# A change to a kernel

A Trainium2 kernel in raw Bass. Each change is traced through the code before it is run; then its result is given, and at the end why.

## The inputs

From the reference program:

~~~python
D_MODEL = 1024
BATCH = 1
SEQ = 512
DEPTH = 2
GRID_W = 64
CTX_LEN = 256
EPS = 1e-6
N_MOD = 6
HY_WIDTH = 512
HY_ORDER = 2
HY_BANDS = 16
HY_EMB = 1 + 2 * HY_BANDS
HY_FFN = 64
SHORT_K = 3
HY_FAST_DECAY = 0.3
HY_SLOW_DECAY = 1.5
HY_TARGET = 1e-2
MLA_HEADS = 8
QK_NOPE = 64
QK_ROPE = 32
V_DIM = 64
Q_LORA = 384
KV_LORA = 256
ROPE_PAIRS = QK_ROPE // 4
ROPE_BASE = 10000.0
ATTN_SCALE = (QK_NOPE + QK_ROPE) ** -0.5
Q_BLOCK = 128
N_GROUPS = 8
EXP_PER_GROUP = 8
N_EXPERTS = N_GROUPS * EXP_PER_GROUP
TOP_K = 2
D_EXPERT = 256
MOE_BLOCK = 128
HY_COLS = (HY_ORDER + 1) * HY_WIDTH
MLA_END = HY_COLS + Q_LORA + KV_LORA + QK_ROPE
IN_COLS = MLA_END + 2 * D_MODEL
kernel_name = "hyena_mla_hier_moe_dit_trunk"
~~~

The reference program's inputs, by name, type and shape:

~~~text
x: float32 [1, 512, 1024]
c: float32 [1, 1024]
ctx: float32 [1, 256, 1024]
c_ctx: float32 [1024]
w_ada: float32 [2, 1024, 6144]
b_ada: float32 [2, 6144]
norm1_g: float32 [2, 1024]
w_in: float32 [2, 1024, 4256]
q_norm_g: float32 [2, 384]
kv_norm_g: float32 [2, 256]
w_uq: float32 [2, 384, 768]
w_ukv: float32 [2, 256, 1024]
sc_w: float32 [2, 3, 1536]
sc_b: float32 [2, 1536]
flt_w1: float32 [2, 33, 64]
flt_b1: float32 [2, 64]
flt_freq: float32 [2, 64]
flt_w2: float32 [2, 64, 64]
flt_b2: float32 [2, 64]
flt_w3: float32 [2, 64, 2048]
flt_bias: float32 [2, 2, 512]
w_hy_o: float32 [2, 512, 1024]
w_mla_o: float32 [2, 512, 1024]
w_out: float32 [2, 1024, 1024]
norm2_g: float32 [2, 1024]
w_router_g: float32 [2, 1024, 8]
b_router_g: float32 [2, 8]
w_router_e: float32 [2, 1024, 64]
b_router_e: float32 [2, 64]
w_gate_e: float32 [2, 64, 1024, 256]
w_up_e: float32 [2, 64, 1024, 256]
w_down_e: float32 [2, 64, 256, 1024]
final_g: float32 [1024]
~~~

## The kernel

This version passes the check below. Parts that the changes do not touch are left out, as marked.

~~~python
import itertools
import math
from contextlib import ExitStack, contextmanager
import concourse.bass as bass
from concourse import mybir
import numpy as np
F32 = mybir.dt.float32
I32 = mybir.dt.int32
ACT = mybir.ActivationFunctionType
ALU = mybir.AluOpType
AX = mybir.AxisListType
P = 128
D = 1024
KC = D // P
SEQ, CTX = 512, 256
TOK = SEQ + CTX
XT, CT = SEQ // P, CTX // P
TT = TOK // P
# ... lines 19 to 38 left out
NE = NG * EG
# ... lines 40 to 42 left out
RU = 6
# ... lines 44 to 117 left out
    def __init__(self, eng, sem, start=0):
        self.eng, self.sem, self.n = eng, sem, start
# ... lines 120 to 128 left out
def keep_warm(nc, m, bank, n):
    for _ in range(n):
        nc.tensor.matmul(m.ps[:, bank, 0:P], m.ident[:], m.ident[:], start=True, stop=True)
# ... lines 132 to 145 left out
def prepare_stage(nc, m, a, consts, dram, rows_l, rows_g):
# ... lines 147 to 180 left out
    with stage(nc, "prep", sems, bufs) as (block, s):
        loaded, h_out = [s[f"ada{k}_in"] for k in range(RING)], m.transfers_out
        taps_of, f, out, ss, rn = s["g"], s["f"], s["out"], s["ss"], s["rn"]
        angle, turns = (out[:, i].rearrange("p a b n -> p (a b n)")[:, 0:TOK] for i in range(2))
# ... lines 185 to 458 left out
        def _(dve):
# ... lines 460 to 551 left out
            x, kk = angle, turns
# ... lines 553 to 664 left out
BLEND_SIGNALS = ["g_in", *(f"y{j}_in" for j in range(TT)), "weights_spread", "sum_done", "gain_done", "added", "sq_done", "chain", "root_done", "scaled",
                 "tr_done", "evac_a", "evac_v", "out_done", "out_stored"]
ACT_CHUNKS = 4
def blend(nc, m, l, a, dram, s, homes, streams, out):
    work = [(t, at // P + j) for t, at, n in streams for j in range(n // P)]
    NT = len(work)
# ... lines 671 to 674 left out
    def total(j):
        return m.ps[:, 2 * j:2 * j + 2].rearrange("p b n -> p (b n)") if final else m.resid[:, work[j][1]]
    def early_loads(sp):
        if not final:
            sp.wait_ge(s["down_done"], NE - RU + 2)
# ... lines 680 to 687 left out
    def sync(sp):
        sp.wait_ge(s["late_done"], 1)
        for j, (t, tile) in enumerate(work):
# ... lines 691 to 698 left out
    def gpsimd(pool):
        for j, (t, tile) in enumerate(work):
            for k in range(2):
                nc.gpsimd.tensor_scalar(spread[:, j, k], m.ident[:], m.weight[:, k, tile:tile + 1], None, ALU.mult).then_inc(s["weights_spread"], 1)
    def residual(pe, j):
        for half in range(2):
            nc.tensor.matmul(m.ps[:, 2 * j + half], m.ident[:], m.resid[:, work[j][1], half * 512:(half + 1) * 512], start=True, stop=False)
    def upper_residuals(pe):
        pe.wait_ge(s["yb"], NE)
        pe.wait_ge(s["ht_evac"], NE)
        for j in range(NT // 2, NT):
            residual(pe, j)
    def tensor(pe):
# ... lines 712 to 733 left out
        if not final:
            keep_warm(nc, m, 7, 36)
        for j in range(NT + 2):
            if j < NT:
                sums(j)
            elif not final:
                keep_warm(nc, m, (j - NT) % 2, 12)
            if j >= 2 and not final:
                turn(j - 2)
    def scalar(act):
# ... lines 744 to 754 left out
        def scale(j):
# ... lines 756 to 758 left out
            nc.scalar.mul(scaled[:, j % 2], m.resid[:, work[j][1]], r[:, j:j + 1]).then_inc(s["scaled"], 1)
        def keep(j):
            t, tile = work[j]
# ... lines 762 to 781 left out
    def vector(dve):
# ... lines 783 to 789 left out
        def gate(j):
# ... lines 791 to 793 left out
            nc.vector.tensor_tensor(gated[:, j % 2], m.ps[:, 2 * (j % 2):2 * (j % 2) + 2].rearrange("p b n -> p (b n)"), g[:, work[j][0]],
                                    ALU.mult).then_inc(s["gain_done"], 1)
        def add(j):
            dve.wait_ge(s["gain_done"], j + 1)
            resid = m.resid[:, work[j][1]]
            nc.vector.tensor_tensor(resid, resid, gated[:, j % 2], ALU.add).then_inc(s["added"], 1)
        def keep(j):
            t, tile = work[j]
# ... lines 802 to 835 left out
def hyena_in_stage(nc, m, l, w_in, streams, early, then):
# ... lines 837 to 844 left out
    with stage(nc, f"hyin{l}", ["t1_done", "t2_done", "t3_done", "t4_done", "s1_done", "s2_done", "s3_done", "s4_done",
# ... lines 846 to 882 left out
        def _(pe):
            def product(bank, lhs, rhs):
                for k in range(KH):
                    ins = nc.tensor.matmul(m.ps[:, bank, 0:H], lhs[:, k], rhs[:, k], start=k == 0, stop=k == KH - 1)
                return ins
# ... lines 888 to 898 left out
            for i in range(NP):
# ... lines 900 to 903 left out
                product(B1, a11, u11).then_inc(s["p1_done"], 1)
                before(pe, "c11_done", i)
                product(B2, a12, u21).then_inc(s["p2_done"], 1)
                pe.wait_ge(s["s4_done"], i + 1)
                before(pe, "c12_done", i)
                product(B3, s4, u22).then_inc(s["p3_done"], 1)
# ... lines 910 to 912 left out
                product(B6, s2, t2).then_inc(s["p6_done"], 1)
# ... lines 914 to 919 left out
                product(B5, s1, t1).then_inc(s["p5_done"], 1)
# ... lines 921 to 923 left out
                product(B1, s3, t3).then_inc(s["p7_done"], 1)
                pe.wait_ge(s["t4_done"], 1)
                before(pe, "c21_done", i)
                product(B4, a22, t4).then_inc(s["p4_done"], 1)
                if turned:
                    transposes(2 * i - 1)
            keep_warm(nc, m, 4, 16)
# ... lines 931 to 1038 left out
def conv_stage(nc, m, l, streams, consts, dram, early, w_in, latent):
# ... lines 1040 to 1051 left out
    chunks = XT // 2
    bufs += [("other", [P, chunks, 2 * HALF]), ("z", [P, 2, chunks, 2, HALF]), ("t", [P, 2, chunks, 2, HALF]),
             ("u", [P, 2, chunks, 2, HALF]), ("y", [P, 2, 2, chunks, 2, HALF]), ("wkr", [P, KC, 2 * ROPE])]
# ... lines 1055 to 1283 left out
def qkv_stage(nc, m, l, w_in, w_ukv, consts, streams_q, latent, values, then):
    both = spans(True)
    tiles_of = [sum(n for _, _, n in streams_q) // P, TT]
    turns = [(k, j) for k in (1, 0) for j in range(tiles_of[k])]
    order = (*range(QC, QC + KVC), *range(QC))
    wv, wv_in = values
    with stage(nc, f"qkv{l}", ["rope_in", "turned", "sq_done",
# ... lines 1291 to 1309 left out
        def _(pe):
# ... lines 1311 to 1318 left out
            def rows(k):
                for n, (kind, j) in enumerate(turns):
# ... lines 1321 to 1342 left out
        def _(dve):
            link = Chain(dve, s["dve"])
            def diagonals(turn, k):
# ... lines 1346 to 1350 left out
                for n, (kind, j) in enumerate(turns):
# ... lines 1352 to 1381 left out
def attention_stage(nc, m, l, a, streams_q, early, values_w, then):
# ... lines 1383 to 1405 left out
    with stage(nc, f"attn{l}", ["swapped", "key_copied", "v_done", "v_evac", "proj_done", "rot_done", "proj_act", "rotated",
# ... lines 1407 to 1589 left out
        def _(dve):
# ... lines 1591 to 1617 left out
            def output(g):
                i, at, k0, nk, past = groups[g]
                dve.wait_ge(s["pv_done"], g + 1)
                nc.vector.tensor_copy(m.ya[:, i, at:at + GQ], m.ps[:, 6, 0:GQ]).then_inc(s["o_done"], 1)
# ... lines 1622 to 1645 left out
def merge_stage(nc, m, l, a, streams, early, then):
# ... lines 1647 to 1649 left out
    X, Y, Z, W = range(4)
    u = m.u
    u11, u12, u21, u22 = (u[:, k * KH:(k + 1) * KH, n * H:(n + 1) * H] for k in range(2) for n in range(2))
    with stage(nc, f"merge{l}", ["t1_done", "t2_done", "t3_done", "t4_done", "s1_done", "s2_done", "s3_done", "s4_done",
# ... lines 1654 to 1672 left out
        def _(pool):
# ... lines 1674 to 1682 left out
            def mix(c):
                pool.wait_ge(s["prod_done"], c + 1)
                g = gates(c)
                nc.gpsimd.tensor_tensor(m.mix[:, c, 0:n_tok].rearrange("p (h n) -> p h n", h=2), g[:, 0:2], g[:, 2:4], ALU.add).then_inc(s["mix_done"], 1)
            weight_sums(0)
            weight_sums(1)
            for c in range(KC):
                mix(c)
# ... lines 1691 to 1693 left out
        def _(pe):
            def product(bank, lhs, rhs):
                for k in range(KH):
                    ins = nc.tensor.matmul(m.ps[:, bank, 0:H], lhs[:, k], rhs[:, k], start=k == 0, stop=k == KH - 1)
                return ins
            def gate_products(c):
# ... lines 1700 to 1702 left out
                product(X, a11, u11).then_inc(s["p1_done"], 1)
# ... lines 1704 to 1708 left out
                product(Y, s2, t2).then_inc(s["p6_done"], 1)
# ... lines 1710 to 1714 left out
                product(Z, s1, t1).then_inc(s["p5_done"], 1)
                pe.wait_ge(s["p1_kept"], c + 1)
                product(X, a12, u21).then_inc(s["p2_done"], 1)
# ... lines 1718 to 1721 left out
                product(Y, s3, t3).then_inc(s["p7_done"], 1)
                pe.wait_ge(s["s4_done"], c + 1)
                pe.wait_ge(s["p5_kept"], c + 1)
                product(Z, s4, u22).then_inc(s["p3_done"], 1)
# ... lines 1726 to 1729 left out
                product(W, a22, t4).then_inc(s["p4_done"], 1)
            def branches(c):
                if c >= 1:
                    pe.wait_ge(s["prod_done"], c)
                for k, z in ((2 * KC, m.yh), (2 * KC + HC, m.ya)):
                    for h in range(2):
                        last = product(4 + (2 if z is m.ya else 0) + h, w[:, c % 2, k:k + HC], z[:, :, h * H:(h + 1) * H])
# ... lines 1737 to 1808 left out
def out_stage(nc, m, l, dram, streams, early, picks, first_rows, gathered, router_loads, then, freed):
    work = [(t, at // P + j) for t, at, n in streams for j in range(n // P)]
    NT, NS = len(work), len(streams)
# ... lines 1812 to 1817 left out
    with stage(nc, f"out{l}", ["gates_in", "rows_in", "mm_done", "prod_done", "added", "sq_done", "var_done", "root_done", "r_done", "gained", "utok_done", "u_out", "zeroed", "rows_kept",
                               "spread", "const_done", "const_kept", "gains_kept", "tr_done", "ut_done", "lg_done", "lg_evac", "both_done", "total_done", "rank_done",
                               "slots_done", "listed", "soft_ready", "exps", "weighed", "dve"],
               [("gap", [P, 8]), ("ut", [P, KC, P]), ("g", [P, NS, 3, D]), ("t", [P, HALF]), ("sq", [P, HALF]), ("utok", [P, D]),
                ("ss", [P, NT, 2]), ("var", [P, NT]), ("tmp", [P, NT]), ("r", [P, NT]), ("const", [P, NS, 2, R]),
                *([("wr_c", [P, KC, R])] if NS > 1 else []), ("lgb", [P, R]), ("lg", [P, R]), ("c", [P, NG]), ("row", [P, 8]),
                ("hot_g", [P, 2, NG]), ("picked", [P, NG]), ("soft", [P, 2, NE]), ("hot", [P, 2, EG]), ("val", [P, EG]), ("e", [P, NG]), ("ex", [P, 2, 2]), ("turn", [P, NG]),
                ("big", [P, 2, NE]), ("both", [P, NE]), ("before", [P, 2, NE]), ("slot", [P, 2, SLOTS]), ("tag", [P, 2, NE]),
                ("late", [SLOTS, NE]), ("table", [P, NT])]) as (block, s):
        wrg = [wr] + ([s["wr_c"]] if NS > 1 else [])
        spread = [s["ut"][:], s["utok"][:].rearrange("p (c q) -> p c q", q=P)]
        CONST = P
        def cols(half):
            return slice(half * HALF, (half + 1) * HALF)
        @block.sync
        def _(sp):
            sp.wait_ge(m.mod_rows, 16 * (DEPTH + 1))
            router_loads(sp)
            for k, of in ((0, lambda t: mod_row(dram, l, t, 2)), (1, lambda t: gain_row(dram, l, t, 1)), (2, lambda t: mod_row(dram, l, t, 3))):
                for t in range(NS):
# ... lines 1838 to 1859 stand in the diff
                for t in range(NS):
                    for c in range(KC):
                        last = nc.tensor.matmul(m.ps[:, 6, CONST + t * R:CONST + (t + 1) * R], spread[t][:, c], wr[:, c], start=c == 0, stop=c == KC - 1)
                last.then_inc(s["const_done"], 1)
            def turn(j, half):
                tile = work[j][1]
                pe.wait_ge(s["added"], 2 * j + half + 1)
                if j >= 1:
                    pe.wait_ge(s["ut_done"], 2 * (j - 1) + half + 1)
                for c in range(KC // 2):
                    at = half * HALF + c * P
                    last = nc.tensor.transpose(m.ps[:, 4 + half, c * P:(c + 1) * P], m.resid[:, tile, at:at + P], m.ident[:])
                last.then_inc(s["tr_done"], 1)
            def logits(j):
                pe.wait_ge(s["gains_kept"], 1)
                pe.wait_ge(s["ut_done"], 2 * j + 2)
                if j >= 1:
                    pe.wait_ge(s["lg_evac"], j)
                for c in range(KC):
                    last = nc.tensor.matmul(m.ps[:, 6, 0:R], s["ut"][:, c], wrg[work[j][0]][:, c], start=c == 0, stop=c == KC - 1)
                last.then_inc(s["lg_done"], 1)
            def rank(j):
                pe.wait_ge(s["both_done"], j + 1)
                if j >= 1:
                    pe.wait_ge(s["slots_done"], j)
                nc.tensor.matmul(m.ps[:, 2 * (j % 2) + 1, 0:NE], m.ones[:], s["before"][:, j % 2], start=True, stop=False)
                nc.tensor.matmul(m.ps[:, 2 * (j % 2) + 1, 0:NE], triu[:], s["both"][:], start=False, stop=True).then_inc(s["rank_done"], 1)
            def lists(j):
                pe.wait_ge(s["slots_done"], j + 1)
                for k in range(2):
                    last = nc.tensor.matmul(m.ps[0:SLOTS, 7, 0:NE], s["slot"][:, k], s["tag"][:, k],
# ... lines 1891 to 1900 stand in the diff
                product(j, 1)
                if j == 0:
                    constants()
                else:
                    rank(j - 1)
            pe.wait_ge(s["prod_done"], 2 * (NT - 1))
            turn(NT - 1, 0)
            keep_warm(nc, m, 0, 2)
            turn(NT - 1, 1)
            keep_warm(nc, m, 0, 3)
            logits(NT - 1)
            lists(NT - 2)
            keep_warm(nc, m, 0, 16)
            rank(NT - 1)
            pe.wait_ge(s["total_done"], 1)
            nc.tensor.matmul(m.ps[:, 5, 0:NE], m.ones[:], s["before"][:, NT % 2], start=True, stop=True).then_inc(s["rank_done"], 1)
            keep_warm(nc, m, 0, 2)
            lists(NT - 1)
            keep_warm(nc, m, 0, 8)
        @block.scalar
        def _(act):
            def square(j, half):
# ... lines 1923 to 1925 left out
                nc.scalar.activation(s["sq"][:], m.resid[:, work[j][1], cols(half)], ACT.Square, scale=1.0 / 32,
# ... lines 1927 to 1938 left out
            def store(j):
                tile = work[j][1]
# ... lines 1941 to 1977 left out
        def _(dve):
            link = Chain(dve, s["dve"])
            def over(ap, *shape):
# ... lines 1981 to 1983 left out
            def gate(j, half):
                t, tile = work[j]
                done = 2 * j + half
                dve.wait_ge(s["mm_done"], done + 1)
# ... lines 1988 to 1999 left out
            def gained(j, half):
                t, tile = work[j]
                if j >= 1:
                    dve.wait_ge(s["u_out"], 16 * j)
                else:
                    dve.wait_ge(s["const_done"], 1)
                    dve.wait_ge(s["rows_in"], 32 * NS)
                dve.wait_ge(s["added"], 2 * j + half + 1)
                nc.vector.tensor_tensor(s["utok"][:, cols(half)], m.resid[:, tile, cols(half)], s["g"][:, t, 1, cols(half)], ALU.mult).then_inc(s["gained"], 1)
            def rows(j):
                dve.wait_ge(s["gained"], 2 * j + 2)
                nc.vector.scalar_tensor_tensor(s["utok"][:], s["utok"][:], s["r"][:, j:j + 1], s["g"][:, work[j][0], 2], ALU.mult, ALU.add).then_inc(s["utok_done"], 1)
            def constants():
# ... lines 2013 to 2019 left out
                for t in reversed(range(NS)):
                    last = nc.vector.tensor_tensor(wrg[t][:], wr[:], over(m.gain[:, l, t, 1, :, None], KC, R), ALU.mult)
# ... lines 2022 to 2027 left out
            def selection(j):
                t, tile = work[j]
# ... lines 2030 to 2035 left out
                link(nc.vector.tensor_tensor(big, by_group, over(hot_g[:, :, None], NG, EG), ALU.mult))
# ... lines 2037 to 2040 left out
                link(nc.vector.tensor_tensor(sel[:, :, j].rearrange("p k (g j) -> p k g j", g=NG), over(hot_g[:, None, :, None], 2, NG, EG),
                                             over(s["hot"][:, :, None, :], 2, NG, EG), ALU.mult))
                nc.vector.tensor_tensor(s["both"][:], sel[:, 0, j], sel[:, 1, j], ALU.add).then_inc(s["both_done"], 1)
                dve.wait_ge(s["both_done"], j + 1)
                link_total = nc.vector.tensor_tensor(s["before"][:, (j + 1) % 2], s["before"][:, j % 2], s["both"][:], ALU.add)
# ... lines 2046 to 2053 left out
                nc.vector.tensor_tensor(s["tag"][:], sel[:, :, j], over(first[:, 0:TT + 1:TT, None], 2, NE), ALU.mult)
            def weights_begun(j):
                t = work[j][0]
# ... lines 2057 to 2062 left out
                link(nc.vector.tensor_tensor(s["soft"][:], sel[:, :, j], over(s["lg"][:, None, NG:R], 2, NE), ALU.mult))
# ... lines 2064 to 2068 left out
                dve.wait_ge(s["exps"], j + 1)
                link(nc.vector.tensor_tensor(s["picked"][:], s["e"][:], s["hot_g"][:, j % 2], ALU.mult))
                link(nc.vector.tensor_reduce(row(6), s["picked"][:], axis=AX.X, op=ALU.add))
                link(nc.vector.tensor_tensor(row(7), row(4), row(5), ALU.mult))
                link(nc.vector.reciprocal(row(7), row(7)))
                link(nc.vector.tensor_tensor(row(7), row(7), row(6), ALU.mult))
                nc.vector.tensor_scalar_mul(m.weight[:, :, j], s["ex"][:, 1], row(7)).then_inc(s["weighed"], 1)
            def ranked(j):
                dve.wait_ge(s["rank_done"], j + 1)
                link(nc.vector.tensor_tensor(s["big"][:], sel[:, :, j], over(m.ps[:, 2 * (j % 2) + 1, None, 0:NE], 2, NE), ALU.mult))
                link(nc.vector.tensor_reduce(pos[:, :, j], s["big"][:], axis=AX.X, op=ALU.add))
                if j >= 1:
                    dve.wait_ge(s["listed"], j)
                nc.vector.tensor_tensor(s["slot"][:], over(iota[:, None, 0:SLOTS], 2, SLOTS), over(pos[:, :, j:j + 1], 2, SLOTS),
                                        ALU.is_equal).then_inc(s["slots_done"], 1)
            for t in range(NS):
                nc.vector.tensor_copy(spread[t], over(m.mod[:, l, t, 3 * KC:4 * KC, None], KC, P)).then_inc(s["spread"], 1)
            by_turn = s["before"][:, 0].rearrange("p (e k) -> p k e", k=2)
            nc.vector.memset(by_turn[:, 0], 0.0)
            link(nc.vector.memset(by_turn[:, 1], SHIFT / P))
            dve.wait_ge(s["gates_in"], 16 * NS)
# ... lines 2090 to 2099 stand in the diff
                else:
                    constants()
                    gained(j, 0)
                gained(j, 1)
                if 1 <= j < NT - 1:
                    weights(j - 1)
                root(j)
                rows(j)
            selection(NT - 1)
            weights(NT - 2)
            ranked(NT - 1)
            dve.wait_ge(s["rank_done"], NT + 1)
            nc.vector.tensor_copy(cnt[:], m.ps[:, 5, 0:NE])
            weights_begun(NT - 1)
            dve.wait_ge(s["listed"], NT)
            listed = m.ps[0:SLOTS, 7, 0:NE]
            link(nc.vector.tensor_scalar(s["late"][:], listed, -float(TOK), -float(TOK), ALU.is_ge, ALU.mult))
            nc.vector.scalar_tensor_tensor(m.rows[0:SLOTS, 0:NE], listed, float(NO_ROW), s["late"][:], ALU.add, ALU.add)
            nc.vector.tensor_scalar_add(m.table[0:SLOTS, 0:NE], listed, float(NO_ROW)).then_inc(s["rows_kept"], 1)
            weights_ready(NT - 1)
# ... lines 2120 to 2122 left out
def chip_memory(nc, ctx):
    def sb(name, shape, dtype=F32):
        return ctx.enter_context(nc.sbuf_tensor(name, shape, dtype))
# ... lines 2126 to 2138 left out
    m.over = sb("over", [P, 1 + overflow_blocks(TOK)], I32)
    m.ps = ctx.enter_context(nc.psum_tensor("ps", [P, 8, 512], F32))
    return m
def mixers(nc, m, l, a, consts, dram, late, begun):
    last = l == DEPTH - 1
    streams = spans(not last)
    def buffer(scope, name, shape):
        return scope.enter_context(nc.sbuf_tensor(f"{name}{l}", shape, F32))
    def signals(name, n):
        return [nc.alloc_semaphore(f"{name}{l}_{k}") for k in range(n)]
    with ExitStack() as whole, ExitStack() as until_qkv, ExitStack() as until_conv:
# ... lines 2150 to 2161 left out
        with ExitStack() as part:
# ... lines 2163 to 2171 left out
            latent = {"w": until_qkv.enter_context(nc.sbuf_tensor(f"w_qkv{l}", [P, KC, QL + KVL], F32, side="right")),
                      "kv": until_qkv.enter_context(nc.sbuf_tensor(f"raw_kv{l}", [P, KVC, TOK], F32, side="right")),
# ... lines 2174 to 2176 left out
        m.ya = buffer(whole, "ya", [P, HC, TOK])
# ... lines 2178 to 2195 left out
        m.mix = late.enter_context(nc.sbuf_tensor(f"mix{l}", [P, KC, TOK], F32, side="right"))
# ... lines 2197 to 2239 left out
                                    start=c == 0, stop=c == 1)
    return last
def strided_transposes(nc, ps, src, n, ident):
    for c in range(n):
        last = nc.tensor.transpose(ps[:, c * SLOTS:(c + 1) * SLOTS], src.rearrange("p (q c) -> p c q", c=n)[:, c], ident[0:SLOTS, 0:SLOTS])
    return last
def load_gate_up(eng, a, l, e, w, sem):
    for k, name in enumerate(("w_gate_e", "w_up_e")):
        eng.dma_start(gate_up_part(w)[:, k], a[name][l, bass.ds(e, 1)].rearrange("o (p c) n -> p (o c) n", p=P)).then_inc(sem, 16)
def load_down(eng, a, l, e, w, sem):
    eng.dma_start(down_part(w), a["w_down_e"][l, bass.ds(e, 1)].rearrange("o (p c) n -> p (o c) n", p=P)).then_inc(sem, 16)
def load_expert(eng, a, l, e, w, gu_sem, down_sem):
    load_gate_up(eng, a, l, e, w, gu_sem)
    load_down(eng, a, l, e, w, down_sem)
def moe_stage(nc, m, l, a, dram, ring, homes, streams, picks, first_loads, first_rows, out):
    slots, gu_in, down_in = ring
    wgu, wd = [gate_up_part(w) for w in slots], [down_part(w) for w in slots]
    n_tok = sum(n for _, _, n in streams)
    NT = n_tok // P
    NOV = overflow_blocks(n_tok)
# ... lines 2260 to 2266 stand in the diff
    if n_tok < TOK:
        below, above = below + above, []
    at = -(-nc.sbuf_base // 32) * 32
    for _, shape in below:
        at += -(-4 * math.prod(shape[1:]) // 32) * 32
    assert at == xg_at
    bufs = [*below, ("first_xg", [P, D]), *above,
            ("ob", [P, 2, NT]), ("at", [P, 2, NT]), ("oe", [P, NOV]),
            ("late", [SLOTS, NOV]), ("xg", [SLOTS, GR - 1, D]), ("xt", [P, 2, KC, SLOTS]), ("gated", [P, 2, DE]), ("ht", [P, 2, 2, SLOTS]),
            ("rows_out", [P, 2, D])] + ([("row_gate", [P, 512])] if gated_rows else [])
    with stage(nc, f"moe{l}", sems, bufs) as (block, s):
        late = late_experts(nc, m, l, a, dram, s, ring, first_xg, n_tok, gated_rows)
        joined = blend(nc, m, l, a, dram, s, homes, streams, out)
        gathered, scattered = [first_gathered, s["g1"], s["g2"]], [s["s0"], s["s1"]]
        xg, xt, ht, y = [first_xg, *(s["xg"][:, k] for k in range(GR - 1))], s["xt"], s["ht"], s["rows_out"][0:SLOTS]
        h, sg = s["gated"][0:SLOTS], s["gated"]
        scratch = s["rows_out"][:].rearrange("p b n -> p (b n)")
        big = scratch[:, 0:2 * NT * NE].rearrange("p (k t e) -> p k t e", k=2, t=NT)
        cmp = scratch[:, 0:NOV * NE].rearrange("p (o e) -> p o e", o=NOV)
# ... lines 2286 to 2294 stand in the diff
                for b in range(RU):
                    body(i * RU + b, b, i)
            for b in range(NE % RU):
                body(NE // RU * RU + b, b, NE // RU)
        def inner(j):
            return not isinstance(j, int)
        @block.sync
        def _(sp):
            def next_gate_up(j, b):
                wait(sp, s["gu_done"], j - (RU - 1))
                load_gate_up(sp, a, l, j, slots[b], gu_in[b])
            def next_down(j, b):
                wait(sp, s["down_done"], j - (RU - 1))
                load_down(sp, a, l, j, slots[b], down_in[b])
            first_loads(sp)
            if gated_rows:
                for half in range(2):
                    sp.dma_start(s["row_gate"][half * SLOTS:(half + 1) * SLOTS],
                                 dram["mod"][l, 0, 5, half * 512:(half + 1) * 512].partition_broadcast(SLOTS)).then_inc(s["row_gate_in"], 16)
            next_gate_up(RU, 0)
            with sp.Fori(1, NE // RU) as i:
                for b in range(1, RU + 1):
                    next_gate_up(i * RU + b, b % RU)
                    next_down(i * RU + b - 1, b - 1)
            for j in range(NE // RU * RU + 1, NE):
                next_gate_up(j, j % RU)
                next_down(j - 1, (j - 1) % RU)
            next_down(NE - 1, (NE - 1) % RU)
# ... lines 2323 to 2326 left out
        def _(pool):
# ... lines 2328 to 2336 left out
            def scatter(j):
                pool.wait_ge(s["ya"], j + 1)
                pool.wait_ge(s["yb"], j + 1)
# ... lines 2340 to 2350 left out
        def _(pe):
            def x_transposes(j, b, r):
                wait(pe, gathered[b % GR], r * (RU // GR * 16) + (b // GR * 16 + 16))
                wait(pe, s["x_evac"], j - 1)
                pe.sem_inc(s["turns"], 1)
                strided_transposes(nc, m.ps[:, 2 + b % 2], xg[b % GR], KC, m.ident).then_inc(s["xt_done"], 1)
            def down(j, b, landed):
                wait(pe, down_in[b], landed)
                wait(pe, s["ht_evac"], j + 1)
                wait(pe, s["ya"], j - 1)
                wait(pe, s["yb"], j - 1)
                down_both(nc, m.ps[:, 5 + b % 2], ht[:, b % 2], wd[b]).then_inc(s["down_done"], 1)
            def body(j, b, r):
                wait(pe, gu_in[b], r * 32 + 32)
                wait(pe, s["x_evac"], j + 1)
                wait(pe, s["h_done"], j - 1)
                gate_up(nc, m.ps[:, b % 2], xt[:, b % 2], wgu[b]).then_inc(s["gu_done"], 1)
                if inner(j) or j + 1 < NE:
                    x_transposes(j + 1, (b + 1) % RU, r + (b + 1) // RU)
                if inner(j) or j >= 1:
                    down(j - 1, (b - 1) % RU, r * 16 + (16 if b else 0))
                wait(pe, s["h_done"], j + 1)
                wait(pe, s["ht_evac"], j)
                pe.sem_inc(s["turns"], 1)
                strided_transposes(nc, m.ps[:, 4], h[:, b % 2], 2, m.ident).then_inc(s["ht_done"], 1)
            def late_lists():
                pe.wait_ge(s["late_slots"], 1)
                for k in range(2):
                    for j in range(NT):
# ... lines 2380 to 2386 stand in the diff
            if gated_rows:
                joined.upper_residuals(pe)
            late.tensor(pe)
            joined.tensor(pe)
        def copy_y(eng, sem, copy, half):
            def run(j, b):
                wait(eng, s["down_done"], j + 1)
                if inner(j):
                    eng.wait_ge(scattered[b % 2], (j - (b % 2)) * 8)
                else:
                    wait(eng, scattered[b % 2], 16 * (j // 2))
                copy(y[:, b % 2, half * 512:(half + 1) * 512], m.ps[half * SLOTS:(half + 1) * SLOTS, 5 + b % 2]).then_inc(sem, 1)
            return run
        @block.scalar
        def _(act):
            def copy(out, in_):
                return nc.scalar.activation(out, in_, ACT.Copy)
            y_half = (lambda j, b: None) if gated_rows else copy_y(act, s["ya"], copy, 0)
            def x_copy(j, b):
                wait(act, s["xt_done"], j + 1)
                wait(act, s["gu_done"], j - 1)
                copy(xt[:, b % 2], m.ps[:, 2 + b % 2].rearrange("p (c q) -> p c q", c=KC)).then_inc(s["x_evac"], 1)
            def body(j, b, r):
                wait(act, s["gu_done"], j + 1)
                wait(act, s["h_done"], j - 1)
# ... lines 2412 to 2417 stand in the diff
            rounds(act, body)
            y_half(NE - 1, (NE - 1) % RU)
            late.scalar(act)
            joined.scalar(act)
        @block.vector
        def _(dve):
            def gated(half):
                return lambda out, in_: nc.vector.tensor_tensor(out, in_, s["row_gate"][half * SLOTS:(half + 1) * SLOTS], ALU.mult)
            if gated_rows:
                first_half, second_half = copy_y(dve, s["ya"], gated(0), 0), copy_y(dve, s["yb"], gated(1), 1)
                def y_half(j, b):
                    first_half(j, b)
                    second_half(j, b)
            else:
                y_half = copy_y(dve, s["yb"], nc.vector.tensor_copy, 1)
            def body(j, b, r):
                wait(dve, s["silu_done"], j + 1)
                wait(dve, s["ht_done"], j - 1)
                nc.vector.tensor_tensor(h[:, b % 2], m.ps[SLOTS:2 * SLOTS, b % 2, 0:DE], sg[SLOTS:2 * SLOTS, b % 2],
                                        ALU.mult).then_inc(s["h_done"], 1)
                if inner(j) or j >= 1:
                    y_half(j - 1, (b - 1) % RU)
                wait(dve, s["ht_done"], j + 1)
                wait(dve, s["down_done"], j - 1)
                nc.vector.tensor_copy(ht[:, b % 2], m.ps[:, 4, 0:2 * SLOTS].rearrange("p (c q) -> p c q", c=2)).then_inc(s["ht_evac"], 1)
            def over(ap, *shape):
                return ap.broadcast_to([P, *shape])
            def late_slots():
                link = Chain(dve, s["dve"])
                link(nc.vector.tensor_scalar(s["late_base"][:], cnt[:], 1.0 / SLOTS, -0.5 - 0.5 / SLOTS, ALU.mult, ALU.add))
                link(nc.vector.tensor_scalar(s["late_base"][:], s["late_base"][:], 0.0, ROUND, ALU.max, ALU.add))
                link(nc.vector.tensor_scalar_sub(s["late_base"][:], s["late_base"][:], ROUND))
                link(nc.vector.tensor_tensor_scan(s["incl"][:], m.ones[:, 0:NE], s["late_base"][:], 0.0, ALU.mult, ALU.add))
                link(nc.vector.tensor_tensor(s["late_base"][:], s["incl"][:], s["late_base"][:], ALU.subtract))
                for k in range(2):
                    last = nc.vector.tensor_tensor(big[:, k], sel[:, k, 0:NT], over(s["late_base"][:, None, :], NT, NE), ALU.mult)
                link(last)
                link(nc.vector.tensor_reduce(s["ob"][:], big, axis=AX.X, op=ALU.add))
                link(nc.vector.tensor_scalar(s["q"][:], pos[:, :, 0:NT], 1.0 / SLOTS, -0.5 + 0.5 / SLOTS, ALU.mult, ALU.add))
                link(nc.vector.tensor_scalar_add(s["q"][:], s["q"][:], ROUND))
                link(nc.vector.tensor_scalar_sub(s["q"][:], s["q"][:], ROUND))
                link(nc.vector.scalar_tensor_tensor(s["at"][:], s["q"][:], -float(SLOTS), pos[:, :, 0:NT], ALU.mult, ALU.add))
                link(nc.vector.tensor_tensor(s["ob"][:], s["ob"][:], s["q"][:], ALU.add))
                link(nc.vector.tensor_scalar(s["q"][:], s["q"][:], 1.0, None, ALU.is_ge))
                link(nc.vector.tensor_tensor(s["ob"][:], s["ob"][:], s["q"][:], ALU.mult))
                link(nc.vector.tensor_scalar_sub(s["ob"][:], s["ob"][:], 1.0))
                rows = iota[:, 90:90 + 2 * TT].rearrange("p (k t) -> p k t", k=2)[:, :, 0:NT]
                for k in range(2):
                    nc.vector.tensor_tensor(s["slot"][:, k], over(iota[:, None, 0:SLOTS], NT, SLOTS), over(s["at"][:, k, :, None], NT, SLOTS), ALU.is_equal)
                    last = nc.vector.tensor_tensor(s["tag"][:, k], over(iota[:, None, 64:64 + NOV], NT, NOV), over(s["ob"][:, k, :, None], NT, NOV), ALU.is_equal)
                link(last)
                for k in range(2):
                    last = nc.vector.tensor_tensor(s["tag"][:, k], s["tag"][:, k], over(rows[:, k, :, None], NT, NOV), ALU.mult)
                last.then_inc(s["late_slots"], 1)
                link(nc.vector.tensor_tensor(cmp, over(s["incl"][:, None, :], NOV, NE),
                                             over(iota[:, 64:64 + NOV][:, :, None], NOV, NE), ALU.is_le))
# ... lines 2474 to 2480 stand in the diff
                dve.wait_ge(s["late_table"], 1)
# ... lines 2482 to 2491 stand in the diff
LATE_LINKS = 19
LATE_LINKS = 19
LATE_SIGNALS = ["late_w_in", "late_idx", "late_g_in", "late_sc_out", "late_pe", "late_x", "late_silu", "late_h", "late_ht", "late_y", "late_block",
                "late_done"]
def late_experts(nc, m, l, a, dram, s, ring, first_xg, n_tok, gated_rows):
    NOV = overflow_blocks(n_tok)
    w = ring[0][0]
    wgu, wd = gate_up_part(w), down_part(w)
    xg, xt, h, sg, ht, y = first_xg, s["xt"][:, 0], s["gated"][0:SLOTS, 0], s["gated"][:, 0], s["ht"][:, 0], s["rows_out"][0:SLOTS, 0]
    row, idx = m.rows[0:SLOTS, 0:1], m.table[0:SLOTS, 0:1]
    lanes = Memory()
    def blocks(eng, n, body):
        with eng.If(n > 0):
            with eng.Fori(0, NOV) as i:
                with eng.If(i < n):
                    body(i)
    def count(eng):
        return eng.value_load(m.over[0:1, 0:1], min_val=0, max_val=NOV)
    def sync(sp):
        sp.sem_inc(s["late_pe"], 4)
        def body(i):
            e = sp.value_load(m.over[0:1, bass.ds(i + 1, 1)], min_val=0, max_val=NE - 1)
# ... lines 2514 to 2516 left out
        blocks(sp, count(sp), body)
    def gpsimd(pool, scattered):
        def body(i):
            pool.wait_ge(s["late_idx"], i + 1)
            pool.sem_inc(s["turns"], 1)
# ... lines 2522 to 2524 left out
            pool.sem_inc(s["turns"], 1)
# ... lines 2526 to 2533 left out
        blocks(pool, n, body)
        pool.sem_inc(s["late_done"], 1)
    def tensor(pe):
        def body(i):
            pe.wait_ge(s["late_g_in"], i * 16 + 16)
            pe.sem_inc(s["turns"], 1)
# ... lines 2540 to 2544 left out
            pe.sem_inc(s["turns"], 1)
# ... lines 2546 to 2548 left out
        blocks(pe, count(pe), body)
    def scalar(act):
        def body(i):
            act.wait_ge(s["late_pe"], i * 4 + 6)
            nc.scalar.activation(sg[SLOTS:2 * SLOTS], m.ps[0:SLOTS, 1, 0:DE], ACT.Silu).then_inc(s["late_silu"], 1)
        blocks(act, count(act), body)
    def vector(dve):
        def body(i):
# ... lines 2557 to 2573 left out
        blocks(dve, count(dve), body)
    lanes.sync, lanes.gpsimd, lanes.tensor, lanes.scalar, lanes.vector = sync, gpsimd, tensor, scalar, vector
    return lanes
EARLY_EXPERTS, FREED_EXPERTS = 3, 4
# ... lines 2578 to 2594 left out
def experts(nc, m, l, a, consts, dram, late, top, out_early, out):
    streams = spans(l < DEPTH - 1)
    n_tok = sum(n for _, _, n in streams)
    with ExitStack() as whole:
        base = -(-nc.sbuf_base // 32) * 32
        gu_in = [nc.alloc_semaphore(f"expert_gu{l}_{b}") for b in range(RU)]
        down_in = [nc.alloc_semaphore(f"expert_down{l}_{b}") for b in range(RU)]
        slots, slot_at = [None] * RU, [None] * RU
# ... lines 2603 to 2605 left out
            home = whole.enter_context(nc.sbuf_tensor(f"w{l}_{b}", [P, SLOT], F32, side=side))[:]
            slots[b] = home if slots[b] is None else slots[b]
            if side == "right":
                slot_at[b] = nc.sbuf_top
        def first_round(sp, of):
            for b in of:
                load_expert(sp, a, l, b, slots[b], gu_in[b], down_in[b])
        for b in range(EARLY_EXPERTS):
            ring_buffer(b, "left")
        m.rows = whole.enter_context(nc.sbuf_tensor(f"rows{l}", [P, NE + overflow_blocks(TOK)], I32))
        picks = {name: whole.enter_context(nc.sbuf_tensor(f"pick_{name}{l}", shape, F32))
                 for name, shape in (("sel", [P, 2, n_tok // P, NE]), ("pos", [P, 2, TT]), ("cnt", [P, NE]), ("iota", [P, IOTA_COLS]))}
        picks["router_in"] = nc.alloc_semaphore(f"router_in{l}")
        with ExitStack() as until_moe:
            for name, shape in (("wr", [P, KC, NG + NE]), ("bias", [P, NG + NE]), ("triu", [P, P])):
                picks[name] = until_moe.enter_context(nc.sbuf_tensor(f"pick_{name}{l}", shape, F32))
            for b in range(FREED_EXPERTS, RU):
                slot_at[b] = top - (RU - b) * SLOT * 4
                slots[b] = nc.alloc_sbuf_tensor_at(f"early_w{l}_{b}", [P, SLOT], F32, offset=slot_at[b])[:]
            xg_at = -(-nc.sbuf_base // 32) * 32 + 32
# ... lines 2626 to 2632 stand in the diff
                at = slot_at[b]
                ring_buffer(b, "right")
                assert at in (None, slot_at[b])
        homes = blend_homes(nc, l, slot_at, base, top, out is not None)
        moe_stage(nc, m, l, a, dram, (slots, gu_in, down_in), homes, streams, picks, lambda sp: first_round(sp, range(EARLY_EXPERTS, FREED_EXPERTS)), (xg_at, xg, gathered), out)
    return None if out is not None else {"at": (base, top), **{name: homes[name] for name in ("u", "w_hy", "w_hy_in")}}
def trunk(nc, a, consts, out):
    ended_signals.clear()
    with ExitStack() as ctx:
        m = chip_memory(nc, ctx)
        dram = {"u": nc.dram_tensor("rows_in", [TOK, D], F32).ap(), "y": nc.dram_tensor("rows_out", [A_ALL, D], F32).ap(),
                "mod": nc.dram_tensor("mod_rows", [DEPTH, 2, N_MOD, D], F32).ap(), "gain": nc.dram_tensor("gain_rows", [DEPTH, 2, 2, D], F32).ap(),
                "h": [[nc.dram_tensor(f"transfer{l}_{t}", [2, P, 2, (SEQ, CTX)[t] // P // 2, 2, HW], F32).ap() for t in range(2)]
                      for l in range(DEPTH)]}
        prepare_stage(nc, m, a, consts, dram, *table_rows(a))
        begun = None
        for l in range(DEPTH):
            with ExitStack() as late:
                top = nc.sbuf_top
                out_early = mixers(nc, m, l, a, consts, dram, late, begun)
# ... lines 2653 to 2673 left out
~~~

## The check

Each version is built for the chip and then run in the instruction-level simulator with its race detector on. The run must end, and the outputs must be finite and agree with the reference within bounds. A version can fail by a data race, a semaphore race, a deadlock, NaN or inf, wrong values, a read of memory that it has not written, or a refusal by the build. The simulator fills memory that was never written with NaN and refuses most reads of bytes that still belong to an earlier tile. The race detector takes semaphore waits and drains, with what follows from them, as order. Queue order serves between TensorE's matmuls and transposes, except in the row-tile case below; on another engine it does not order a compute instruction's write after an earlier compute instruction's read, whatever the distance. It also counts as data races, when nothing orders them, two engines on one PSUM bank and 32-partition quadrant, reads included; two matmuls from different row tiles of one tiling mode into one bank and quadrant; and two Pool instructions in which different Q7 cores both read or both write the same 16 partitions, the cores being counted from each operand's start partition. A wait on an engine's compute instruction covers its earlier compute instructions. Most reads of SBUF or PSUM bytes last written under another tensor's name are refused, padding included.

## Change 1, to the kernel above

~~~diff
--- before.py
+++ after.py
@@ -1838,22 +1838,27 @@
                     sp.dma_start(s["g"][:, t, k], of(t)).then_inc(s["rows_in" if k else "gates_in"], 16)
             then(sp)
             sp.wait_ge(s["mm_done"], 2 * NT)
-            freed(sp)
+            freed(sp, 0)
             sp.wait_ge(s["u_out"], 16 * NT)
+            freed(sp, 1)
         @block.tensor
         def _(pe):
-            def product(j, half):
+            def product(j, half, chunks=range(KC)):
+                if chunks[0] == 0:
+                    product_wait(j, half)
+                tile = work[j][1]
+                for c in chunks:
+                    last = nc.tensor.matmul(m.ps[:, 2 * (j % 2) + half], m.mix[:, c, tile * P:(tile + 1) * P], w[:, half, c],
+                                            start=c == 0, stop=c == KC - 1)
+                if chunks[-1] == KC - 1:
+                    last.then_inc(s["mm_done"], 1)
+            def product_wait(j, half):
                 if j == 0:
                     pe.wait_ge(loaded[half], 16)
                 if j >= 2:
                     pe.wait_ge(s["prod_done"], 2 * (j - 2) + half + 1)
                     if half:
                         pe.wait_ge(s["slots_done"], j - 1)
-                tile = work[j][1]
-                for c in range(KC):
-                    last = nc.tensor.matmul(m.ps[:, 2 * (j % 2) + half], m.mix[:, c, tile * P:(tile + 1) * P], w[:, half, c],
-                                            start=c == 0, stop=c == KC - 1)
-                last.then_inc(s["mm_done"], 1)
             def constants():
                 pe.wait_ge(picks["router_in"], ROUTER_LOADS * 16)
                 pe.wait_ge(s["spread"], NS)
@@ -1891,10 +1896,12 @@
                                             start=j == 0 and k == 0, stop=j == NT - 1 and k == 1)
                 last.then_inc(s["listed"], 1)
             for j in range(NT):
-                product(j, 0)
+                product(j, 0, range(KC // 2))
                 if j >= 1:
                     turn(j - 1, 0)
                     turn(j - 1, 1)
+                product(j, 0, range(KC // 2, KC))
+                if j >= 1:
                     logits(j - 1)
                 if j >= 2:
                     lists(j - 2)
@@ -2090,10 +2097,10 @@
             for j in range(NT):
                 gate(j, 0)
                 if j >= 1:
-                    gained(j, 0)
                     selection(j - 1)
                     weights_begun(j - 1)
                     weights_ready(j - 1)
+                    gained(j, 0)
                 gate(j, 1)
                 if j >= 1:
                     ranked(j - 1)
@@ -2260,7 +2267,7 @@
     sel, pos, cnt, iota = picks["sel"], picks["pos"], picks["cnt"], picks["iota"]
     gated_rows = out is not None
     sems = ["g1", "g2", "s0", "s1", "row_gate_in", "zeroed", "gu_done", "xt_done", "ht_done", "down_done",
-            "silu_done", "x_evac", "ya", "h_done", "ht_evac", "yb", "turns", "dve", "late_slots", "late_table", *LATE_SIGNALS, *BLEND_SIGNALS]
+            "silu_done", "x_evac", "ya", "h_done", "ht_evac", "yb", "turns", "dve", "late_slots", "scratch_free", "late_table", *LATE_SIGNALS, *BLEND_SIGNALS]
     xg_at, first_xg, first_gathered = first_rows
     below = [("slot", [P, 2, NT, SLOTS]), ("q", [P, 2, NT])]
     above = [("tag", [P, 2, NT, NOV]), ("late_base", [P, NE]), ("incl", [P, NE])]
@@ -2286,9 +2293,11 @@
         def wait(eng, sem, n):
             if not isinstance(n, int) or n > 0:
                 eng.wait_ge(sem, n)
-        def rounds(eng, body, after_first=None):
+        def rounds(eng, body, after_first=None, behind_first=None):
             for b in range(RU):
                 body(b, b, 0)
+                if b == 0 and behind_first:
+                    behind_first()
             if after_first:
                 after_first()
             with eng.Fori(1, NE // RU) as i:
@@ -2380,7 +2389,7 @@
                         last = nc.tensor.matmul(m.ps[0:SLOTS, 7, 0:NOV], s["slot"][:, k, j], s["tag"][:, k, j],
                                                 start=k == 0 and j == 0, stop=k == 1 and j == NT - 1)
                 last.then_inc(s["late_table"], 1)
-            keep_warm(nc, m, 7, 28)
+            keep_warm(nc, m, 7, 4)
             x_transposes(0, 0, 0)
             rounds(pe, body, late_lists)
             down(NE - 1, (NE - 1) % RU, (NE - 1) // RU * 16 + 16)
@@ -2412,6 +2421,8 @@
                 nc.scalar.activation(sg[SLOTS:2 * SLOTS, b % 2], m.ps[0:SLOTS, b % 2, 0:DE], ACT.Silu).then_inc(s["silu_done"], 1)
                 if inner(j) or j + 1 < NE:
                     x_copy(j + 1, b + 1)
+                if not inner(j) and j == 1:
+                    act.wait_ge(s["scratch_free"], 1)
                 if inner(j) or j >= 1:
                     y_half(j - 1, (b - 1) % RU)
             x_copy(0, 0)
@@ -2474,7 +2485,7 @@
                 link(nc.vector.tensor_reduce(s["oe"][:], cmp, axis=AX.X, op=ALU.add))
                 link(nc.vector.tensor_scalar(s["oe"][:], s["oe"][:], float(NE - 1), None, ALU.min))
                 nc.vector.tensor_copy(m.over[:, 1:1 + NOV], s["oe"][:])
-                nc.vector.tensor_copy(m.over[:, 0:1], s["incl"][:, NE - 1:NE])
+                nc.vector.tensor_copy(m.over[:, 0:1], s["incl"][:, NE - 1:NE]).then_inc(s["scratch_free"], 1)
             def late_lists():
                 link = Chain(dve, s["dve"], LATE_LINKS)
                 listed = m.ps[0:SLOTS, 7, 0:NOV]
@@ -2482,10 +2493,9 @@
                 link(nc.vector.tensor_scalar(s["late"][:], listed, -float(TOK), -float(TOK), ALU.is_ge, ALU.mult))
                 nc.vector.scalar_tensor_tensor(m.rows[0:SLOTS, NE:NE + NOV], listed, float(NO_ROW), s["late"][:], ALU.add, ALU.add)
                 nc.vector.tensor_scalar_add(m.table[0:SLOTS, NE:NE + NOV], listed, float(NO_ROW))
-            late_slots()
             if gated_rows:
                 dve.wait_ge(s["row_gate_in"], 32)
-            rounds(dve, body, late_lists)
+            rounds(dve, body, late_lists, late_slots)
             y_half(NE - 1, (NE - 1) % RU)
             late.vector(dve)
             joined.vector(dve)
@@ -2626,7 +2636,7 @@
             xg = nc.alloc_sbuf_tensor_at(f"first_rows{l}", [SLOTS, D], F32, offset=xg_at)[:]
             gathered = nc.alloc_semaphore(f"first_rows_in{l}")
             out_stage(nc, m, l, dram, streams, out_early, picks, xg, gathered, lambda sp: router_loads(sp, l, a, consts, picks),
-                      lambda sp: first_round(sp, range(EARLY_EXPERTS)), lambda sp: first_round(sp, range(FREED_EXPERTS, RU)))
+                      lambda sp: first_round(sp, range(EARLY_EXPERTS)), lambda sp, k: first_round(sp, (FREED_EXPERTS + k,)))
             late.close()
             assert top == nc.sbuf_top
             for b in reversed(range(EARLY_EXPERTS, RU)):
~~~

### Trace

**Step 1. Hunks in order.**
- `out_stage` sync: `freed(sp)` splits into `freed(sp, 0)` after `mm_done` 2·NT and `freed(sp, 1)` after `u_out` 16·NT.
- PE: `product` takes `chunks`; its waits move to `product_wait`; `mm_done` is raised only with chunk 7.
- PE loop: `turn(j-1, 0)` and `turn(j-1, 1)` (banks 4, 5) stand between two halves of the group in bank 2·(j%2).
- DVE loop: `gained(j, 0)` moves behind `weights_ready(j - 1)`.
- `moe_stage`: new semaphore `scratch_free`; `rounds` gains `behind_first`; bank 7 warming goes 28→4.
- ACT waits `scratch_free` 1 at j = 1; DVE raises it on the `m.over[:, 0:1]` copy.
- DVE: `late_slots` moves from before the rounds to behind body(0).
- `experts`: the lambda takes k and loads `FREED_EXPERTS + k`.

**Step 2. Freed loads.** k = 0 gives expert 4, k = 1 gives expert 5, which is the old `range(4, 6)` once each, so `gu_in[4]`, `gu_in[5]` and the down semaphores get the same totals. Expert 4 keeps its old condition. Expert 5 keeps that condition and adds one. Could `u_out` wait on expert 5? The row stores wait for rows, not for ring loads, and sync already waited `u_out` 16·NT afterwards. Nothing moves earlier.

**Step 3. Split product, arguments.** `product(j, 0, range(4))` has `chunks[0] == 0`, so it waits; `start` is set at c = 0 only; `chunks[-1]` is 3, so no increment. `product(j, 0, range(4, 8))` does not wait and increments at c = 7. `product(j, 1)` uses range(8) and does both. `mm_done` still counts 2j+1, then 2j+2. At j = 0 the halves are adjacent. `product_wait` is defined before any call runs.

**Step 4. Does the interruption damage the partial sum?** At j = 1 the open group is in bank 2 and the transposes go to banks 4 and 5; at j = 2 the open group is in bank 0. The Trainium skill's PSUM page says that a first matmul clears bits only in its own 2 KiB bank, so those of bank 0 or 2 stay set. Does another engine touch the open bank meanwhile? `gate(j-2, 0)` has read it, by `prod_done` 2(j-2)+1. `ranked(j-2)` reads 2·(j%2)+1, another bank. No collision.

**Step 5. Does the new PE order close a cycle?** Now `mm_done` 2j+1 comes after `turn(j-1, 1)`, which needs `added` 2j and, for j ≥ 2, `ut_done` 2j-2.
- j = 1: `added` 2. DVE `gained(0, 1)` waits for the same value before `gate(1, 0)` waits `mm_done` 3, so `added` 2 did not depend on `mm_done` 3.
- j = 3: `added` 6 likewise stands before `gate(3, 0)`. `ut_done` 4 was already required by `logits(1)` in trip 2, ahead of `product(3, 0)`.
- Last trip, j = NT-1: the same relations hold, and the tail is unchanged.

ACT's loop is left out. Were it to square the first half of tile j before evacuating tile j-1, the square would need `mm_done` 2j+1, which needs the transposes of j-1 but not their evacuation: `turn(j-1, 1)` waits only 2j-2. No cycle there either.

**Step 6. Moved `gained(j, 0)`.** It waits `u_out` 16j and `added` 2j+1, then writes the first half of `utok`. The printed waiter on `gained` is `rows(j)`, at 2j+2, still later. Could `selection(j-1)` need it? `logits(j-1)` needs `ut_done`, fed from `m.resid` through `turn`, not `utok`. The second part of `product(j, 0)` waits on nothing. `store(j-1)` was already free to run. No cycle appears.

**Step 7. Did `selection` lean on the waits of `gained`?** The wait for `added` 2j+1 covered earlier DVE instructions through `gate(j, 0)`. One unlinked read before is the `m.weight` multiply of `weights(j-2)`, reading `ex` and `row(7)`. Printed writes to `row(7)` come in the next `weights`, behind many links. `both`, last written in `selection(j-2)`, is read by PE `rank(j-2)`, and `ranked(j-2)` waited `rank_done`. `hot_g` is double buffered. The opening lines of `selection`, 2030-2035, are left out; an uncovered first write there would be the only opening, and no printed line shows one. In the other direction, `utok` was read by `rows(j-1)` and by the store; `u_out` 16j follows both and is still inside `gained`.

**Step 8. `late_slots` scratch.** `big` takes 2·6·64 = 768 floats of `rows_out`, and `cmp` takes NOV·64 from the same start, so y slots 0 and perhaps 1. Who writes y early? ACT `y_half(0)` in body(1), previously ordered through body(0)'s `h_done` chain. That chain no longer covers `late_slots`, but `act.wait_ge(s["scratch_free"], 1)` stands immediately before it. The increment is on the last `m.over` copy, behind the linked reduce of `cmp`, so it covers every scratch access. ACT `y_half(1)` comes later still.

DVE's own `y_half(0)` in body(1) also writes slot 0. Its queue order would not settle the write after the read, but `link(tensor_reduce(s["oe"], cmp))` waits for that read. In the gated layer both halves are on DVE, so the same link serves; ACT's extra wait is met once. Pool scatters y only after `ya` and `yb`.

**Step 9. Deadlock around `scratch_free`.** DVE body(0) needs `silu_done` 1 and `ht_done` 1; neither needs y. `late_slots` waits only its own chain. ACT body(1) does silu(1) and `x_copy(2)` before the new wait. PE body(1) then stalls at `h_done` 2, which DVE gives after `late_slots`, with silu(1) already issued. `down(0)` needs `ht_evac` 1 from body(0). In loop trips `inner(j)` is true, so the wait never recurs.

**Step 10. Chain and readers.** Links in `late_slots`: five up to the subtract, `big` 6, `ob` 7, `q` 8-10, `at` 11, `ob` 12, `q` 13, `ob` 14-15, tag 16, `cmp` 17, `oe` 18-19. That is 19 = `LATE_LINKS`; `late_lists` still follows after body(5). PE waits `late_slots` 1 after its own body(5), and DVE provides it before body(1). `m.over` is read by late loads after the rounds; it is written before `h_done` 2, which PE awaits, and the other engines wait on PE progress beyond that. `cnt`, `sel`, `pos`, `iota` stay unwritten by body(0).

**Step 11. Remaining places.** Bank 7 warming is PE only and precedes PE's list matmuls; fewer repeats alter no result. One more semaphore makes about 52 in this stage, and how `stage` recycles them is left out; one more seems small. No buffer grows.

**Step 12. Weighing.** No fault was found. The riskiest new access is ACT's write of y slot 0 against DVE's `big`/`cmp`, closed by the `scratch_free` wait at j = 1 and the increment on the last copy. What risk remains lies in the unseen first lines of `selection`, as a possible race, and in the unseen ACT loop. The forecast is that the version passes.

Verdict before the run: it passes the check (chance of passing: 85 in 100).

### Result

The version passed the check. It also gave the right result on a Trainium2 chip.

## Why change 1 passed

A near version failed with a data race:

~~~text
RaceCondition: Single-core race (core 0)
WRITE(moe0_rows_out) without proper synchronization with prior op READ(moe0_rows_out) which is DVE instruction #1055, but this WRITE is only synchronized with DVE instructions through #1047.
Prior Instruction I-9399 : DVE TensorReduce wait:S[moe0_dve]>=6 out=[dt.float32@moe0_ob_set:[[12, 128], [1, 12]]] in=[dt.float32@moe0_rows_out_set:[[2048, 128], [64, 12], [1, 64]]] op=AluOpType.add axis=AxisListType.X  update:S[moe0_dve]++1
[cut]
~~~

From that version to this one:

~~~diff
--- before.py
+++ after.py
@@ -2268,5 +2268,5 @@
     gated_rows = out is not None
     sems = ["g1", "g2", "s0", "s1", "row_gate_in", "zeroed", "gu_done", "xt_done", "ht_done", "down_done",
-            "silu_done", "x_evac", "ya", "h_done", "ht_evac", "yb", "turns", "dve", "late_slots", "late_table", *LATE_SIGNALS, *BLEND_SIGNALS]
+            "silu_done", "x_evac", "ya", "h_done", "ht_evac", "yb", "turns", "dve", "late_slots", "scratch_free", "late_table", *LATE_SIGNALS, *BLEND_SIGNALS]
     xg_at, first_xg, first_gathered = first_rows
     below = [("slot", [P, 2, NT, SLOTS]), ("q", [P, 2, NT])]
@@ -2422,4 +2422,6 @@
                 if inner(j) or j + 1 < NE:
                     x_copy(j + 1, b + 1)
+                if not inner(j) and j == 1:
+                    act.wait_ge(s["scratch_free"], 1)
                 if inner(j) or j >= 1:
                     y_half(j - 1, (b - 1) % RU)
@@ -2484,5 +2486,5 @@
                 link(nc.vector.tensor_scalar(s["oe"][:], s["oe"][:], float(NE - 1), None, ALU.min))
                 nc.vector.tensor_copy(m.over[:, 1:1 + NOV], s["oe"][:])
-                nc.vector.tensor_copy(m.over[:, 0:1], s["incl"][:, NE - 1:NE])
+                nc.vector.tensor_copy(m.over[:, 0:1], s["incl"][:, NE - 1:NE]).then_inc(s["scratch_free"], 1)
             def late_lists():
                 link = Chain(dve, s["dve"], LATE_LINKS)
~~~

The easiest place to break was the scratch in `rows_out`. `late_slots` lays `big` and `cmp` over `s["rows_out"]`, and ACT's `y_half(0)` writes `y[:, 0]` in the same bytes. With `late_slots()` ahead of `rounds`, ACT's write waited for `down_done`, which needs `h_done` and `ht_evac` from DVE instructions behind the whole of `late_slots`. Run behind body(0), `late_slots` falls after those increments, so this chain no longer covers it.

The near version shows the result. Its message names a DVE TensorReduce with `wait:S[moe0_dve]>=6`, reading 12 rows of 64 from `moe0_rows_out` into `moe0_ob`: `link(nc.vector.tensor_reduce(s["ob"][:], big, ...))`. The write was ordered only through #1047, the read being #1055. The message does not name the writer; likely it is ACT's `y_half(0)` copy.

`act.wait_ge(s["scratch_free"], 1)` at j == 1 stands before that copy. The increment sits on the `m.over[:, 0:1]` copy, behind the linked reduces of `big` and `cmp`. The deciding rule comes from the check: a wait on an engine's compute instruction covers its earlier compute instructions. The new wait closes no cycle, since `late_slots` waits only on its own chain and ACT has issued silu(1) and `x_copy(2)` first.

The trace in hindsight. Step 8 decided it: it named ACT's write of y slot 0 against `big` and `cmp`, saw that "That chain no longer covers `late_slots`", and closed it with the `scratch_free` wait. Its link count in step 10 fits the message's `>=6` for the reduce into `ob`. Step 11's "about 52" is one short: the printed lists give 21 + 12 + 20 = 53 names, without consequence. Step 7 left the opening lines of `selection` open and step 5 relied on a guess about ACT's unseen loop; the pass settles both for the simulator, and the chip run gave the right result.

To carry over. When a block that borrows another buffer as scratch is moved behind the instructions whose increments used to cover it, find the first write of that buffer by another engine and check that its wait reaches an increment behind the last scratch access.
